# A change to a kernel

A Trainium2 kernel in Tile. Each change is traced through the code before it is run; then its result is given, and at the end why.

## The inputs

From the reference program:

~~~python
D_MODEL = 1024
BATCH = 1
SEQ = 512
DEPTH = 1
DEC_BATCH = 8
DEC_SEQ = 1
PAST_LEN = 4096
PAGE_SIZE = 128
M_HEADS = 4
M_HEAD_DIM = 128
M_WIDTH = M_HEADS * M_HEAD_DIM
M_CONV = 4
M_CHUNK = 64
N_HEADS = 8
N_KV_HEADS = 2
N_GROUP = N_HEADS // N_KV_HEADS
N_HEAD_DIM = 64
N_WIDTH = N_HEADS * N_HEAD_DIM
N_KV_WIDTH = 2 * N_KV_HEADS * N_HEAD_DIM
CMP_BLOCK = 32
CMP_STRIDE = 16
SLC_BLOCK = 64
N_SELECT = 16
WINDOW = 512
WIN_QBLOCK = 128
SEL_QBLOCK = 32
ATTN_SCALE = N_HEAD_DIM ** -0.5
REL_BUCKETS = 32
REL_MAX_DIST = 128
PEER_HEADS = 8
PEER_KEYS = 128
PEER_EXPERTS = PEER_KEYS * PEER_KEYS
PEER_QDIM = 256
PEER_TOPK = 16
PEER_TOKEN_BLOCK = 128
DN_ALPHA = (2 * DEPTH) ** 0.25
DN_BETA = (8 * DEPTH) ** -0.25
LN_EPS = 1e-5
NEG = -1e30
FORCE_SCORE = 1e4
IN_WIDTHS = (M_WIDTH, M_WIDTH, M_WIDTH, M_HEADS, M_HEADS, N_WIDTH, N_KV_WIDTH, N_KV_WIDTH, N_KV_WIDTH, 3 * N_HEADS, D_MODEL, D_MODEL)
IN_DIM = sum(IN_WIDTHS)
_first_inputs = setup_inputs
~~~

The reference program's inputs, by name, type and shape:

~~~text
x_prompt: float32 [1, 512, 1024]
x_sample: float32 [8, 1, 1024]
cache_cmp_kv: float32 [1, 320, 128, 2, 2, 64]
cache_slc_kv: float32 [1, 320, 128, 2, 2, 64]
page_table: int32 [8, 32]
state_win_kv: float32 [1, 8, 512, 2, 2, 64]
state_mlstm_C: float32 [1, 8, 4, 128, 128]
state_mlstm_n: float32 [1, 8, 4, 128]
state_mlstm_m: float32 [1, 8, 4]
state_mlstm_conv: float32 [1, 8, 3, 512]
w_in: float32 [1, 1024, 4896]
m_conv_w: float32 [1, 4, 512]
m_conv_b: float32 [1, 512]
m_wq: float32 [1, 4, 128, 128]
m_wk: float32 [1, 4, 128, 128]
m_gate_bias: float32 [1, 2, 4]
m_norm_g: float32 [1, 512]
cmp_pe: float32 [1, 2, 32, 64]
cmp_w1: float32 [1, 2, 2048, 64]
cmp_w2: float32 [1, 2, 64, 64]
rel_bias: float32 [32, 8]
w_up_m: float32 [1, 512, 1024]
w_up_n: float32 [1, 512, 1024]
w_out: float32 [1, 1024, 1024]
ln1_g: float32 [1, 1024]
ln1_b: float32 [1, 1024]
ln2_g: float32 [1, 1024]
ln2_b: float32 [1, 1024]
peer_wq: float32 [1, 1024, 2048]
peer_subkeys: float32 [1, 2, 128, 128]
peer_u: float32 [1, 16384, 1024]
peer_v: float32 [1, 16384, 1024]
~~~

## The kernel

This version passes the check below. Parts that the changes do not touch are left out, as marked.

~~~python
import math
from contextlib import ExitStack
import numpy as np
import concourse.bass as bass
import concourse.tile as tile
from concourse import mybir
F32 = mybir.dt.float32
FR = mybir.dt.float32r
I32 = mybir.dt.int32
U32 = mybir.dt.uint32
AF = mybir.ActivationFunctionType
OP = mybir.AluOpType
AX = mybir.AxisListType
PSUM = bass.MemoryType.PSUM
NT = 4
TP = 512
TS = 8
TA = TP + TS
HT = TA // 2
T0 = 128
TR = TA - T0
NEG = -1e30
NL, NR = 6, 3
# ... lines 24 to 30 stand in the diff
LN_EPS = 1e-5
ALPHA = 2.0 ** 0.25
KSC = 128 ** -0.5
def body(tc, I, O):
    nc = tc.nc
    V, A, T, G, S = nc.vector, nc.scalar, nc.tensor, nc.gpsimd, nc.sync
    def pool(stack, name, bufs=1, side="left"):
        return stack.enter_context(tc.tile_pool(name=name, bufs=bufs, side=side, reuse_waits="tile"))
    es = ExitStack()
    cst = pool(es, "cst")
    sm = pool(es, "sm", 3)
    dr = es.enter_context(tc.tile_pool(name="dr", bufs=1, space=bass.MemoryType.DRAM))
    banks, act = {}, {}
    def psum(stack, name, **n):
        banks.clear()
# ... lines 46 to 51 stand in the diff
    def copy(i, out, in_, scale=None):
        if i % 2 == 0:
            A.activation(out, in_, AF.Copy, scale=1.0 if scale is None else scale)
        elif scale is None:
            V.tensor_copy(out, in_)
        else:
            V.tensor_scalar(out, in_, scale, None, op0=OP.mult)
    def split(hi, lo, raw, gps=False):
        A.activation(hi, raw, AF.Copy)
        (G if gps else V).tensor_tensor(lo, raw, hi.bitcast(F32), op=OP.subtract)
    def gelu2(out, x, t):
        A.activation(t, x, AF.Square, scale=math.sqrt(0.044715))
        V.scalar_tensor_tensor(t, t, 1.0, x, op0=OP.add, op1=OP.mult)
        A.activation(t, t, AF.Tanh, scale=math.sqrt(2.0 / math.pi))
        V.scalar_tensor_tensor(out, t, 1.0, x, op0=OP.add, op1=OP.mult)
    ct = cst.tile([128, CONST_ARR.shape[1]], F32, name="consts")
    A.dma_start(ct, I["consts"])
    cc = {name: ct[0:p, o:o + n] for name, (p, o, n) in CONSTS.items()}
    ident = cc["ident"]
    ones = cst.tile([128, 128], F32, name="ones")
    V.memset(ones, 1.0)
    nhalf = cst.tile([128, 32], F32, name="nhalf")
    V.memset(nhalf, -0.5)
    gb = cst.tile([4, 2], F32, name="gb")
    A.dma_start(gb, I["gate_bias"])
    cwb = cst.tile([128, 4, 5], F32, name="cwb")
    A.dma_start(cwb, I["conv_wb"])
    esR = ExitStack()
    resA = pool(esR, "resA")
    mT = resA.tile([128, 4, TA], F32, name="mT")
    nT = resA.tile([128, 4, TA], F32, name="nT")
    x0 = resA.tile([128, 1024], F32, name="x0")
    esQ = ExitStack()
    resB = pool(esQ, "resB", 1, "right")
    esM = ExitStack()
    ap_ = pool(esM, "samp", 1, "right")
    qT = resB.tile([128, 4, TA], F32, name="qT")
    gsig = resB.tile([128, 5, 24], F32, name="gsig")
    esB = ExitStack()
    mp = pool(esB, "mp", 1, "right")
    esK = ExitStack()
    kp = pool(esK, "kp", 1, "right")
    esX = ExitStack()
    xp = pool(esX, "xp", 1, "right")
    esA = ExitStack()
    ring = pool(esA, "ring", 2, "right")
    def chunk(src, n=256):
        raw = ring.tile([128, 8, n], F32, name="wraw")
        S.dma_start(raw, src)
        hi = ring.tile([128, 8, n], FR, name="whi")
        lo = ring.tile([128, 8, n], FR, name="wlo")
        split(hi, lo, raw)
        return hi, lo
    turn = [0]
    def feat(w, x, o, m):
        turn[0] += 1
        q = [(pm, pt)[turn[0] % 2]() for a in range(2)]
        for k in range(8):
# ... lines 110 to 114 left out
    def tok(w, x, j):
        turn[0] += 1
        q = (pm, pt)[turn[0] % 2]()
# ... lines 118 to 123 left out
    X = [xp.tile([128, 8, TA], FR, name="x" + n) for n in ("hi", "lo")]
    esT = ExitStack()
    xr = pool(esT, "xr", 4, "right")
    raws = []
    for c in range(0, 8, 2):
        raw = xr.tile([128, 2, TA], F32, name="xraw")
        S.dma_start(raw, I["xT"][:, c:c + 2])
        raws.append(raw)
    for c in range(8):
        split(X[0][:, c], X[1][:, c], raws[c // 2][:, c % 2])
    esT.close()
# ... lines 135 to 147 left out
    def queries1():
        for c in range(2):
            w = chunk(I["w_main"][9 + c])
            for m in range(2):
                for a, q in enumerate(feat(w, X, m * 128, 128)):
                    copy(a, half(qT[:, 2 * c + m], a), q, -0.125)
                yield
    for _ in queries1():
        pass
    w = chunk(I["w_misc"], 88)
    for a, q in enumerate(feat(w, X, 0, 88)):
# ... lines 159 to 161 left out
    q = pt()
# ... lines 163 to 170 left out
    for a in range(2):
        for g in range(2):
            src = qT[g * 64:g * 64 + 64, :, TP:].rearrange("p (k i) b -> p k i b", k=2)
            for k in range(2):
                copy(k, qs[a * 64:a * 64 + 64, :, k, g::2].rearrange("p b i -> p i b"), src[:, k], -1.0)
    q = pd()
# ... lines 177 to 187 left out
    q = pd()
# ... lines 189 to 192 left out
    V.tensor_reduce(g3, t3, axis=AX.X, op=OP.add)
    esT = ExitStack()
    lt = pool(esT, "lt", 2, "right")
# ... lines 196 to 201 left out
    for o, n in ((0, 512), (512, 386)):
        oh = lt.tile([33, 512], F32, name="oh")
        A.dma_start(oh[:, :n], I["oneh_s"][:, o:o + n])
        q = pd()
# ... lines 206 to 211 left out
    ln = lt.tile([8, 640], F32, name="ln", bufs=1)
    for o, n in ((0, 512), (512, 128)):
        oh = lt.tile([33, 512], F32, name="oh")
        A.dma_start(oh[0:33, :n], I["oneh_p"][:, o:o + n])
        q = pd()
# ... lines 217 to 224 left out
    q = pd()
# ... lines 226 to 233 left out
    def project():
        for c in range(2):
            w = chunk(I["w_main"][c])
            for m in range(2):
                for a, q in enumerate(feat(w, X, m * 128, 128)):
                    copy(a, half(uT[:, 2 * c + m, 3:], a), q)
                yield
        for c in range(2):
            w = chunk(I["w_main"][2 + c])
            for j in range(5):
                q = tok(w, X, j)
                copy(j, vt[:q.shape[0], j, 2 * c:2 * c + 2, :128], q.rearrange("p (a b) -> p a b", a=2))
                yield
        for c in range(2):
            w = chunk(I["w_main"][4 + c])
            for j in range(5):
                q = tok(w, X, j)
# ... lines 251 to 254 left out
        for c in range(3):
            w = chunk(I["w_main"][6 + c])
            for j in range(5):
                q = tok(w, X, j)
# ... lines 259 to 266 left out
    def softmax_rows(sc, n):
        mx = sm.tile([64, 1], F32, name="mx1")
        su = sm.tile([64, 1], F32, name="su1")
        V.tensor_reduce(mx, sc[:, :n], axis=AX.X, op=OP.max, negate=True)
# ... lines 271 to 274 left out
    def new_value(acc, sc_col, br, first):
        pb = sm.tile([64, TS], F32, name="pb")
        V.tensor_scalar(pb, cc["maskb"], sc_col, None, op0=OP.mult)
        q = pd()
# ... lines 279 to 281 left out
        T.matmul(acc[:, 0:64], kv[br][0:TS, 4, 128:256], pn, start=first, stop=True, skip_group_check=True)
    def add_out(acc, dst, first=False):
        for k in range(2):
            o = dst[:, :, k]
            p = acc[k * 64:k * 64 + 64, 0:64].rearrange("p (b k g) -> p b k g", b=TS, k=2)[:, :, k]
            if first:
# ... lines 288 to 293 left out
    def compress(bs):
        for b in bs:
            q2 = [pc(), ebank()]
            for g in range(4):
                pg = cw.tile([128, 2048], F32, name="pg", bufs=2).rearrange("p (i a b c d) -> p i a b c d", i=8, a=8, b=2, c=2)
# ... lines 299 to 312 left out
            for c in range(2):
                qv = q2[c].rearrange("p (h n) -> p h n", h=2)
                t0 = cw.tile([64, 512], F32, name="hs", bufs=2).rearrange("p (h n) -> p h n", h=2)
# ... lines 316 to 319 left out
                q = pd()
# ... lines 321 to 330 left out
    def weave(main, *fill):
        due = [0.0] * len(fill)
        for _ in main:
            for i, (g, r) in enumerate(fill):
                due[i] += r
                while due[i] >= 1:
                    due[i] -= 1
                    next(g, 0)
    def chain(*gs):
        for g in gs:
            yield from g
    esT.close()
    for _ in project():
        pass
    esA.close()
    esX.close()
    pcp = pool(esK, "pcp", 1, "right")
    def prompt_compress():
        XT = pcp.tile([128, 2, 2, 256], F32, name="XT")
        for c in range(2):
            q = pt()
# ... lines 352 to 357 left out
        for c in range(2):
            qk = pm()[:, 0:64].rearrange("p (h n) -> p h n", h=2)
# ... lines 360 to 367 left out
            q = pm()
# ... lines 369 to 377 left out
    for _ in prompt_compress():
        pass
    esK.close()
    esC = ExitStack()
    at = pool(esC, "at")
    aw = pool(esC, "aw", 2)
# ... lines 384 to 387 left out
    for br in range(2):
        q = pt()
# ... lines 390 to 394 left out
    esW = ExitStack()
# ... lines 396 to 400 left out
    prf = cw.tile([128, 256], F32, name="hs", bufs=2)
# ... lines 402 to 406 left out
    mr = pool(esB, "mr", 1, "right")
    mw = pool(esB, "mw", 1, "right")
# ... lines 409 to 436 left out
    q = pt()
# ... lines 438 to 458 left out
    q = pt()
# ... lines 460 to 462 left out
    q = pt()
# ... lines 464 to 466 left out
    q = pt()
# ... lines 468 to 474 left out
    def head(h):
        c2 = mw.tile([128, TA], F32, name="c2")
        acc = mw.tile([128, TA], F32, name="acc")
        for part, n, at in ((0, TP, lambda j: uT[:, h, j:j + TP]),
                            (TP, TS, lambda j: cs0[:, h, j] if j < 3 else uT[:, h, 3 + TP:])):
# ... lines 480 to 488 left out
        for w, dst, sc in ((mwq, mq, 0.5), (mwk, mk, 0.5 * KSC)):
            for a in range(2):
                q = pm()
# ... lines 492 to 494 left out
        q = pm()
# ... lines 496 to 498 left out
        q = pt()
# ... lines 500 to 503 left out
        pmb = pm()
        T.matmul(pmb, cc["eye4"][:, h:h + 1].to_broadcast([4, 128]), nM, start=True, stop=True)
        sw = []
        for i in range(4):
# ... lines 508 to 512 left out
            q = pm()
            T.matmul(q[:, :n], mk[:, 128 * i:128 * i + 128], mq[:, 128 * i:TP], start=True, stop=True)
            V.tensor_tensor(D, q[:, :n], D, op=OP.mult)
            sw.append(D)
            yield
        for j in range(4):
            q = pt()
# ... lines 520 to 534 left out
        q = pt()
# ... lines 536 to 549 left out
        q = pt()
# ... lines 551 to 558 left out
        for a in range(2):
            q = pm()
# ... lines 561 to 570 left out
        q = pt()
# ... lines 572 to 592 left out
        q = pt()
        for j in range(5):
# ... lines 595 to 597 left out
            if j == 4:
                copy(h, mT[:, h, 0:TP], q)
                q = pt()
            T.transpose(q[:, (j % 4) * 128:(j % 4) * 128 + m], hh[:m, j], ident[0:m, 0:m])
        V.tensor_copy(mT[:, h, TP:], q[:, 0:TS])
    def heads():
        for h in range(4):
            yield from head(h)
        S.dma_start(O["n_sT"], n0)
    def window():
        sT = wp.tile([128, 4, 64], F32, name="wsT")
        psw = pc()
        def half_window(b, c, name):
            t = wp.tile([128, 512], F32, name=name, bufs=3).rearrange("p (i c) -> p i c", i=4)
# ... lines 612 to 616 left out
        for b in range(TS):
            wk = half_window(b, 0, "kg")
            q = pd()
# ... lines 620 to 622 left out
            KT = wp.tile([128, 512], F32, name="KT", bufs=2)
# ... lines 624 to 628 left out
        q = pd()
        for i in range(4):
            T.transpose(q[0:64, i * 128:(i + 1) * 128], sT[:, i], ident)
        sc = wp.tile([64, 1025], F32, name="sc")[:, 0:513]
# ... lines 633 to 636 left out
        q = pd()
# ... lines 638 to 641 left out
        acc = pc()
# ... lines 643 to 652 left out
    def tail():
        room = cw.tile([128, 2048], F32, name="pg", bufs=2)
        q = pd()
# ... lines 656 to 661 left out
        q = pd()
# ... lines 663 to 669 left out
        V.tensor_reduce(pss, chk.rearrange("p (j c) -> p j c", c=4), axis=AX.X, op=OP.add)
# ... lines 671 to 681 left out
        q = pd()
# ... lines 683 to 685 left out
        acc = pc()
# ... lines 687 to 691 left out
        q = pd()
# ... lines 693 to 696 left out
    for br in range(2):
        kn = ap_.tile([128, TS], F32, name=f"kn{br}")
        q = pd()
        T.transpose(q[:, 0:TS], kv[br + 1][0:TS, 4, 0:128], ident[0:TS, 0:TS])
        V.tensor_copy(kn, q[:, 0:TS])
        q = pd()
# ... lines 703 to 705 left out
        V.tensor_reduce(snew[:, br:br + 1], tn, axis=AX.X, op=OP.add)
        V.tensor_tensor(snew[:, br:br + 1], snew[:, br:br + 1], lines[:, 897:898], op=OP.add)
    def prompt_tiles(js):
        for j in js:
            tk = slice(j * 128, j * 128 + 128)
            nw = 8 * j + 7
            acc = po()
            q = pm()
            for m in range(4):
                T.matmul(q[:, m * 64:m * 64 + 64], qT[:, m, tk], kc[:, m // 2].rearrange("p a n -> p (a n)"), start=True, stop=True)
            sc = aw.tile([128, 8, 32], F32, name="scc")
            s_ = sc[:, :, 0:nw]
            o0 = 415 - 128 * j
            V.tensor_tensor(s_, q[:, 0:256].rearrange("p (h w) -> p h w", h=8)[:, :, 0:nw],
                            Bm[:, :, o0:o0 + 16 * (nw - 1) + 1:16], op=OP.add)
            mx = sm.tile([128, 8], F32, name="mx")
            V.tensor_reduce(mx, s_, axis=AX.X, op=OP.min)
            V.tensor_tensor(s_, s_, mx[:, :, None].to_broadcast([128, 8, nw]), op=OP.subtract)
            A.activation(s_, s_, AF.Exp, scale=-1.0)
            su = sm.tile([128, 8], F32, name="su")
            V.tensor_reduce(su, s_, axis=AX.X, op=OP.add)
            V.tensor_scalar(su, su, 1e-30, None, op0=OP.max)
            V.reciprocal(su, su)
            V.tensor_tensor(su, su, gsig[:, j, 0:8], op=OP.mult)
            if j == 0:
                V.tensor_scalar(su, su, cc["rowok"], None, op0=OP.mult)
            V.tensor_tensor(s_, s_, su[:, :, None].to_broadcast([128, 8, nw]), op=OP.mult)
            pT = aw.tile([32, 8, 128], F32, name="pTc", bufs=1)
            for a in range(2):
                q = pt()
                for h in range(4):
                    T.transpose(q[0:nw, h * 128:(h + 1) * 128], sc[:, 4 * a + h, 0:nw], ident)
                copy(a, pT[0:nw, 4 * a:4 * a + 4], q[0:nw].rearrange("p (h t) -> p h t", h=4))
            for a in range(2):
                T.matmul(acc[a * 64:a * 64 + 64], vc[0:nw, a], pT[0:nw, 4 * a:4 * a + 4].rearrange("p h t -> p (h t)"),
                         start=True, stop=False, skip_group_check=True)
            yield
            W = 128 * (j + 1)
            for h in range(8):
                b0 = (h % 2) * 64
                a = h // 4
                for br in range(2):
                    q = pm()
                    T.matmul(q[:, :W], qT[b0:b0 + 64, h // 2, tk], Kd[b0:b0 + 64, br, a, :W], start=True, stop=True)
                    sc = aw.tile([128, 512], F32, name="sc", bufs=3)
                    m2 = sm.tile([128, 2], F32, name="m2")
                    V.tensor_tensor_reduce(sc[:, :W], q[:, :W], Bm[:, h, 512 - W:], 1.0, 3e38, OP.add, OP.min, m2[:, 0:1])
                    A.activation(sc[:, :W], sc[:, :W], AF.Exp, bias=m2[:, 0:1], scale=-1.0, accum_out=m2[:, 1:2])
                    V.tensor_scalar(m2[:, 1:2], m2[:, 1:2], 1e-30, None, op0=OP.max)
                    V.reciprocal(m2[:, 1:2], m2[:, 1:2])
                    V.tensor_scalar(sc[:, :W], sc[:, :W], m2[:, 1:2], gsig[:, j, 8 * br + 8 + h:8 * br + 9 + h], op0=OP.mult, op1=OP.mult)
                    q = pt()
                    for i in range(j + 1):
                        T.transpose(q[:, i * 128:(i + 1) * 128], sc[:, i * 128:(i + 1) * 128], ident)
                    pT = aw.tile([128, 512], F32, name="pT")
                    copy(br, pT[:, :W], q[:, :W])
                    for i in range(j + 1):
                        T.matmul(acc[a * 64:a * 64 + 64, (h % 4) * 128:(h % 4) * 128 + 128], kv[br + 1][:, i, 128 + a * 64:192 + a * 64],
                                 pT[:, i * 128:(i + 1) * 128], start=False, stop=br == 1 and i == j, skip_group_check=True)
                    yield
            for a in range(2):
                for b in range(2):
                    copy(b, nT[b * 64:b * 64 + 64, 2 * a:2 * a + 2, tk],
                         acc[a * 64:a * 64 + 64].rearrange("p (i b t) -> p i b t", i=2, b=2)[:, :, b])
            act[f"tile{j}"] = True
    tiles = prompt_tiles(range(4))
# ... lines 772 to 783 stand in the diff
            t = scratch[0:16, at[0] - n:at[0]]
            return t if dtype == F32 else t.bitcast(dtype)
        ptf = small(32)
        pti = small(32, I32)
        t = I["page_table"]
        S.dma_start(pti, bass.AP(tensor=t.tensor, offset=t.offset, ap=[[32, 8], [0, 2], [1, 32]]))
        V.tensor_copy(ptf, pti)
        clf = small(16)
        V.tensor_scalar(clf, self_, 63.0, None, op0=OP.min)
        cli = small(16, I32)
        V.tensor_copy(cli, clf)
        hlf = small(16, I32)
        V.tensor_scalar(hlf, cli, 1, None, op0=OP.bitwise_and)
        V.tensor_scalar(cli, cli, 1, None, op0=OP.logical_shift_right)
        hff = small(16)
        V.tensor_copy(hff, hlf)
        V.tensor_copy(clf, cli)
        eq = small(512).rearrange("p (a b) -> p a b", a=16)
        V.tensor_tensor(eq, clf[:, :, None].to_broadcast([16, 16, 32]), cc["iota"][0:16, None, 0:32].to_broadcast([16, 16, 32]), op=OP.is_equal)
        V.tensor_tensor(eq, eq, ptf[:, None, :].to_broadcast([16, 16, 32]), op=OP.mult)
        row = small(16)
        V.tensor_reduce(row, eq, axis=AX.X, op=OP.add)
        V.tensor_scalar(row, row, 32.0, cc["h16"], op0=OP.mult, op1=OP.add)
        V.scalar_tensor_tensor(row, hff, 8.0, row, op0=OP.mult, op1=OP.add)
        rowx = small(128).rearrange("p (a b) -> p a b", a=16)
        V.tensor_tensor(rowx, row[:, :, None].to_broadcast([16, 16, 8]), cc["iota"][0:16, None, 0:8].to_broadcast([16, 16, 8]), op=OP.add)
        q = pd()
        T.transpose(q[:, 0:16], rowx.rearrange("p s t -> p (s t)"), ident[0:16, 0:16])
        V.tensor_copy(ridx, q[:, 0:16])
    def selected():
        sp = wp
        q = pd()
        T.matmul(q[0:64, 0:16], cc["selGT"], self_, start=True, stop=True)
        e62 = sp.tile([64, 16], F32, name="e62")
        V.tensor_scalar(e62, q[0:64, 0:16], 62.0, None, op0=OP.is_equal)
        sb = sp.tile([64, 8, 16, 8], F32, name="sb")
        dl = sp.tile([64, 64], F32, name="dl")
        V.tensor_scalar(dl, lines[:, 768:832], lines[:, 896:897], None, op0=OP.subtract)
        for t in range(8):
            V.tensor_tensor(sb[:, t], e62[:, :, None].to_broadcast([64, 16, 8]), dl[:, None, t * 8:t * 8 + 8].to_broadcast([64, 16, 8]), op=OP.mult)
        V.tensor_scalar(sb, sb, lines[:, 896:897], None, op0=OP.add)
        V.tensor_copy(sb[:, :, 1], lines[:, 832:896].rearrange("p (t g) -> p t g", t=8))
        V.memset(sb[:, :, 2], NEG)
        psw = pc()
        for bk in range(16):
            b, k = divmod(bk, 2)
            kg = sp.tile([128, 512], F32, name="kg", bufs=3)
            off = bass.IndirectOffsetOnAxis(ap=ridx[:, bk:bk + 1], axis=0)
            G.indirect_dma_start(out=kg, out_offset=None, in_=I["slc_k"], in_offset=off)
            yield
            q = pd()
            for i in range(4):
                T.transpose(q[:, i * 128:(i + 1) * 128], kg[:, i * 128:(i + 1) * 128], ident)
            KT = sp.tile([128, 512], F32, name="KT", bufs=2)
            copy(bk, KT, q)
            for t in range(4):
                T.matmul(psw.rearrange("p (t c) -> p t c", t=8)[:, 2 * t:2 * t + 2, bk * 4:bk * 4 + 4], KT[:, t * 128:(t + 1) * 128],
# ... lines 841 to 844 left out
        for a in range(2):
            q = pd()
            for i in range(4):
                T.transpose(q[0:64, i * 128:(i + 1) * 128], sT[:, 4 * a + i], ident)
            V.tensor_tensor(sc[:, a * 512:(a + 1) * 512], q[0:64], sb[:, 4 * a:4 * a + 4].rearrange("p t s g -> p (t s g)"), op=OP.add)
# ... lines 850 to 852 left out
        q = pd()
# ... lines 854 to 856 left out
        acc = pc()
        for bk in range(16):
            b, k = divmod(bk, 2)
            vg = sp.tile([128, 512], F32, name="vg", bufs=3)
# ... lines 861 to 868 left out
        acc = pc()
# ... lines 870 to 899 left out
    def choose(pw, s, m, H, ctag="cand"):
# ... lines 901 to 910 left out
        ci = pw.tile([128, 8, 16], U32, name="tci")
        for h in range(H):
            top16(sc[:m, h], ci[:m, h], cand[:m, h].rearrange("p a b -> p (a b)"))
            yield 2.0
        iif = pw.tile([128, 8, 2, 16], F32, name="iif")
        V.tensor_copy(iif[:m, :H], ii[:m, :H])
        cj = pw.tile([128, 8, 16], U32, name="cj")
        cf = pw.tile([128, 8, 16], F32, name="cf")
        ef = pw.tile([128, 2, 8, 16], F32, name="ef")
        io = cc["iota"][0:m, None, None, 0:16].to_broadcast([m, H, 16, 16])
        for p, (op, arg) in enumerate(((OP.logical_shift_right, 4), (OP.bitwise_and, 15))):
            V.tensor_scalar(cj[:m, :H], ci[:m, :H], arg, None, op0=op)
            V.tensor_copy(cf[:m, :H], cj[:m, :H])
            V.tensor_tensor(cand[:m, :H], cf[:m, :H, :, None].to_broadcast([m, H, 16, 16]), io, op=OP.is_equal)
            V.tensor_tensor(cand[:m, :H], cand[:m, :H], iif[:m, :H, p, None, :].to_broadcast([m, H, 16, 16]), op=OP.mult)
            V.tensor_reduce(ef[:m, p, :H], cand[:m, :H], axis=AX.X, op=OP.add)
            yield 5.0
        ga = pw.tile([128, 8, 16], F32, name="ga")
        V.tensor_tensor(ga[:m, :H], sc[:m, :H], sc[:m, :H, 0:1].to_broadcast([m, H, 16]), op=OP.subtract)
        A.activation(sc[:m, :H], ga[:m, :H], AF.Exp)
        su = pw.tile([128, 8], F32, name="tsu")
        V.tensor_reduce(su[:m, :H], sc[:m, :H], axis=AX.X, op=OP.add)
        V.reciprocal(su[:m, :H], su[:m, :H])
        V.tensor_tensor(ga[:m, :H], sc[:m, :H], su[:m, :H, None].to_broadcast([m, H, 16]), op=OP.mult)
        return ef, ga
    def ids(ef, ga, m, H, name):
        e2 = resA.tile([128, 16 * H], I32, name="ei" + name)
        g2 = resA.tile([128, 16 * H], F32, name="ga" + name)
        V.scalar_tensor_tensor(ef[:m, 0, :H], ef[:m, 0, :H], 128.0, ef[:m, 1, :H], op0=OP.mult, op1=OP.add)
        V.tensor_copy(e2[:m].rearrange("p (h k) -> p h k", h=H), ef[:m, 0, :H])
        V.tensor_copy(g2[:m].rearrange("p (h k) -> p h k", h=H), ga[:m, :H])
        return e2, g2
    def experts(ei, ga, x, m, n):
        def rows(table, use):
            due = []
            for i in range(n):
                r = ep.tile([128, 1024], F32, name="row", bufs=NR)
                G.indirect_dma_start(out=r[:m], out_offset=None, in_=I[table], in_offset=bass.IndirectOffsetOnAxis(ap=ei[:m, i:i + 1], axis=0))
                due.append((i, r))
                if len(due) == NR:
                    tc.keep_in_program_order(use(*due.pop(0)))
                yield
            for a in due:
                tc.keep_in_program_order(use(*a))
                yield
        at = resA.tile([128, 128], F32, name="at")
        def dot(i, r):
            junk = ep.tile([128, 1024], F32, name="acc")
            return V.scalar_tensor_tensor(junk[:m], r[:m], 1.0, x, op0=OP.mult, op1=OP.mult, accum_out=at[:m, i:i + 1])
        yield from rows("peer_u", dot)
        A.activation(at[:m, :n], at[:m, :n], AF.Gelu_apprx_tanh)
        V.tensor_tensor(at[:m, :n], at[:m, :n], ga[:m, :n], op=OP.mult)
        acc = ep.tile([128, 1024], F32, name="acc")
        def add(i, r):
            if i == 0:
                return V.tensor_scalar(acc[:m], r[:m], at[:m, 0:1], None, op0=OP.mult)
            return V.scalar_tensor_tensor(acc[:m], r[:m], at[:m, i:i + 1], acc[:m], op0=OP.mult, op1=OP.add)
# ... lines 968 to 983 stand in the diff
                    T.matmul(q, x[:, xi, 4 * a + k], w[wi][:, k], start=first and k == 0 and n == 0, stop=last and k == 3 and n == 2)
        def two(name):
            return e1.tile([128, 2, 8, 128], FR, name=name)
        xs = two("ex")
        raw = e1.tile([128, 8, 128], F32, name="emi")
        S.dma_start(raw, I["xT"][:, :, 0:T0])
        split(xs[:, 0], xs[:, 1], raw, True)
        S.dma_start(x0, I["x"][0:T0])
        yield
# ... lines 993 to 1007 stand in the diff
        mi = two("emi")
# ... lines 1009 to 1020 stand in the diff
            yield
        g1 = e1.tile([128, 2, 1024], F32, name="emo")
# ... lines 1023 to 1029 stand in the diff
            t = x0[:, c * 256:(c + 1) * 256]
            V.scalar_tensor_tensor(t, t, 2 * ALPHA, q, op0=OP.mult, op1=OP.add)
        layer_norm(x0, 128, g1[:, 0], g1[:, 1], 4 * LN_EPS)
# ... lines 1033 to 1039 stand in the diff
        yield
        qP = e1.tile([128, 16, 128], F32, name="emi")
# ... lines 1042 to 1061 stand in the diff
            yield
        esD.close()
        s0.append(s)
    s0 = []
    def choose0():
        ef, ga = yield from choose(ec, s0[0].rearrange("p (h c) k -> p h c k", c=2), 128, 8, "s")
# ... lines 1068 to 1077 stand in the diff
            v = lambda t: t.rearrange("p (k n) -> p k n", k=4)
            src = w[:, 4 * c:4 * c + 4]
        else:
            v = lambda t: t.rearrange("p (k n) -> p k n", k=8)
            src = w[c // 2][:, :, c % 2 * 128:c % 2 * 128 + 128]
        S.dma_start(v(raw), src)
        hi, lo = out or [ring.tile([128, 1024], FR, name="w" + x, bufs=3) for x in ("hi", "lo")]
        split(hi, lo, raw)
        return v(hi), v(lo)
    def featR(w, x, ks=range(8)):
        q = fbank()[:, 0:TR]
        for i, k in enumerate(ks):
            for ai, (wi, xi) in enumerate(((0, 0), (0, 1), (1, 0))):
                T.matmul(q, w[wi][:, k], x[xi][:, k], start=i == 0 and ai == 0, stop=i == len(ks) - 1 and ai == 2)
        return q
    def gate(c):
        ths.append([])
        for i in range(2):
            t = ring.tile([128, TR], F32, name=f"th{i}", bufs=NTH)
# ... lines 1097 to 1130 stand in the diff
        acc = yield from experts(*todo[0], x0, 128, 128)
        while "ln2" not in act:
            yield
        finish(0, [acc[:, 0:512], acc[:, 512:]], 128, O["y_p"][0:T0], acc)
        yield
        acc = yield from experts(*todo[1], act["xrep"], 64, 16)
        q = [pc(), pc()]
        for i in range(2):
            T.matmul(q[i][0:TS], cc["maskb"], acc[0:64, i * 512:(i + 1) * 512], start=True, stop=True)
        finish(4, [a[0:TS] for a in q], TS, O["y_s"])
    todo = []
    gen = gathered()
    def samples():
# ... lines 1144 to 1164 stand in the diff
    fbank = pm
    MO = [mf.tile([128, 8, TR], FR, name="mo" + n) for n in ("h", "l")]
    for k in range(8):
        split(MO[0][:, k], MO[1][:, k], (mT[:, k] if k < 4 else nT[:, k - 4])[:, T0:])
    x1 = x1p.tile([128, 4, 1024], F32, name="x1")
    S.dma_start(x1[:, 0:3], I["x"][T0:TP].rearrange("(j p) d -> p j d", p=128))
    S.dma_start(x1[0:TS, 3], I["x"][TP:])
    MI = [mf.tile([128, 8, TR], FR, name="mi" + n) for n in ("h", "l")]
    XN = []
    def up(c):
        w = cut(I["w_up"], c)
        for i in range(2):
            t = ths[c][i]
            V.scalar_tensor_tensor(t, t, 1.0, featR(w, MO, range(4 * i, 4 * i + 4)), op0=OP.add, op1=OP.mult)
        V.tensor_tensor(ths[c][0], ths[c][0], ths[c][1], op=OP.add)
        split(MI[0][:, c], MI[1][:, c], ths[c][0])
        yield
    def rest():
        for c in range(8):
            yield from up(c)
            if c + NTH < 8:
                yield from gate(c + NTH)
        g1, b1 = bcast(mf, "ln1_g"), bcast(mf, "ln1_b")
        XN[:] = [mx_.tile([128, 8, TR], FR, name="x" + n) for n in ("hi", "lo")]
        b6 = mf.tile([128, 4, 2, 6], F32, name="lb")
        def out(j, c, w):
            m = 128 if j < 4 else TS
            q = pm()[:m, :256]
            for k in range(8):
                for ai, (xi, wi) in enumerate(((0, 0), (1, 0), (0, 1))):
                    T.matmul(q, MI[xi][:, k, j * 128 - T0:j * 128 - T0 + m], w[k // 4][wi][:, k % 4],
                             start=k == 0 and ai == 0, stop=k == 7 and ai == 2)
            t = x1[:m, j - 1, c * 256:(c + 1) * 256]
            V.scalar_tensor_tensor(t, t, 2 * ALPHA, q, op0=OP.mult, op1=OP.add)
        for c in range(2):
            w = [cut(I["w_out"][c], a, True) for a in range(2)]
            for j in range(1, 5):
                out(j, c, w)
                yield
        w2 = [cut(I["w_out"][2], a, True) for a in range(2)]
        hold = [mf.tile([128, 8, TR], FR, name="mo" + n).rearrange("p k n -> p (k n)") for n in ("h", "l")]
        w3 = [cut(I["w_out"][3], a, True, [t[:, a * 1024:(a + 1) * 1024] for t in hold]) for a in range(2)]
        for j in range(1, 5):
            m = 128 if j < 4 else TS
            V.bn_stats(b6[:m, j - 1, 0], x1[:m, j - 1, 0:512])
        for j in (4, 1, 2, 3):
            out(j, 2, w2)
            yield
            out(j, 3, w3)
            m = 128 if j < 4 else TS
            x = x1[:m, j - 1]
            V.bn_stats(b6[:m, j - 1, 1], x[:, 512:])
            normed(x, b6[:, j - 1], m, 4 * LN_EPS)
            o = j * 128 - T0
            for a in range(2):
                h = slice(a * 512, a * 512 + 512)
                V.tensor_tensor(x[:, h], x[:, h], g1[:m, h], op=OP.mult)
                V.tensor_tensor(x[:, h], x[:, h], b1[:m, h], op=OP.add)
                q = pt()
                for k in range(4):
# ... lines 1225 to 1231 stand in the diff
    esG = ExitStack()
    qp = pool(esG, "qp", 1, "right")
    qP = qp.tile([128, 16, TR], F32, name="qP")
    skT = qp.tile([128, 2, 128], F32, name="skT")
    S.dma_start(skT, I["skT"])
    def queries():
        for c in range(8):
            for m in range(2):
                copy(m, qP[:, 2 * c + m], featR(cut(I["w_pq"], 2 * c + m), XN))
                yield
    weave(queries(), (gen, RQ))
    esA.close()
    esC = ExitStack()
    pw = pool(esC, "pw")
    def scores(j):
        m = 128 if j < 4 else TS
        s = pw.tile([128, 16, 128], F32, name="s")
        for c in range(4):
            q = pm()
            for i in range(4):
                hp = 4 * c + i
                T.matmul(q[:m, i * 128:(i + 1) * 128], qP[:, hp, j * 128 - T0:j * 128 - T0 + m], skT[:, hp % 2], start=True, stop=True)
            copy(0, s[:m, 4 * c:4 * c + 4], q[:m].rearrange("p (i k) -> p i k", i=4))
        return s
    ND = TP - T0
    gd = dr.tile([16, 128, ND, 8], F32, name="gd")
    ad = dr.tile([NS, 128, ND], F32, name="ad")
    def spread(j, ef, ga):
        kT = []
        for i, t in enumerate((ef[:, 0], ef[:, 1], ga)):
            q = pt()
            T.transpose(q[:, 0:128], t.rearrange("p h k -> p (h k)"), ident)
            d = pw.tile([128, 128], F32, name=f"kT{i}")
            copy(i, d, q[:, 0:128])
            kT.append(d)
        for n0 in range(0, 128, 16):
            st = pw.tile([128, 16, 16, 8], F32, name="st", bufs=2)
            for n1 in range(n0, n0 + 16, 4):
                q = pm()
                a4 = pw.tile([128, 4, 128], F32, name="a4", bufs=2)
                V.tensor_tensor(a4, cc["iota"][:, None, :].to_broadcast([128, 4, 128]),
                                kT[1][:, n1:n1 + 4, None].to_broadcast([128, 4, 128]), op=OP.is_equal)
                for n in range(n1, n1 + 4):
                    b1 = pw.tile([128, 128], F32, name="b1", bufs=8)
                    V.tensor_scalar(b1, cc["iota"], kT[0][:, n:n + 1], kT[2][:, n:n + 1], op0=OP.is_equal, op1=OP.mult)
                    T.matmul(q[:, (n - n1) * 128:(n - n1 + 1) * 128], a4[:, n - n1], b1, start=True, stop=True)
                A.activation(st[:, :, n1 - n0:n1 - n0 + 4].rearrange("p g n a -> p n g a"),
                             q.rearrange("p (n g a) -> p n g a", n=4, a=8), AF.Copy)
                yield 1.3
            S.dma_start(gd[:, :, j * 128 + n0 - T0:j * 128 + n0 - T0 + 16].rearrange("g p n a -> p g n a"), st)
    def stage_a(i):
        raw = yp.tile([128, 8, 128], F32, name="uraw", bufs=2)
        S.dma_start(raw, I["peer_uT"][i])
        hi = yp.tile([128, 8, 128], FR, name="uhi", bufs=3)
        lo = yp.tile([128, 8, 128], FR, name="ulo", bufs=3)
        split(hi, lo, raw)
        q = pc()
        for k in range(8):
            for n, (w, x) in enumerate(((hi, XN[0]), (hi, XN[1]), (lo, XN[0]))):
                T.matmul(q[:, :ND], w[:, k], x[:, k, 0:ND], start=k == 0 and n == 0, stop=k == 7 and n == 2)
        g = yp.tile([128, ND], F32, name="act", bufs=NL)
# ... lines 1293 to 1297 left out
    def stage_b(i):
# ... lines 1299 to 1302 left out
        raw = bp.tile([128, 1024], F32, name="vraw", bufs=4)
        S.dma_start(raw, I["peer_v"][i * 128:(i + 1) * 128])
        v = [bp.tile([128, 1024], FR, name="v" + x) for x in ("hi", "lo")]
        split(v[0], v[1], raw)
        if i < NS:
            w = bp.tile([128, ND], F32, name="wl", bufs=4)
            S.dma_start(w, ad[i])
        else:
            w = act.pop(i)
        V.tensor_tensor(w, w, act["g"][:, :, i % 8], op=OP.mult)
        W = [bp.tile([128, ND], FR, name="w" + x) for x in ("hi", "lo")]
        split(W[0], W[1], w)
# ... lines 1315 to 1319 left out
    def finish(j, acc, m, out, y=None):
        if y is None:
            y = ep.tile([128, 1024], F32, name="row", bufs=NR)
# ... lines 1323 to 1327 left out
    def pick():
        for j in (4, 1, 2, 3):
            s = scores(j)
            if j < 4:
                ef, ga = yield from choose(pw, s.rearrange("p (h c) k -> p h c k", c=2), 128, 8)
                yield 0.0
                yield from spread(j, ef, ga)
            else:
# ... lines 1336 to 1339 left out
                todo.append(ids(*(yield from choose(pw, s64, 64, 1)), 64, 1, "s"))
    xrep = yp.tile([64, 1024], F32, name="xrep", bufs=1)
    for i in range(2):
        q = pc()
# ... lines 1344 to 1347 left out
    for c in pick():
        us += c
        ug += c
        while ug > CGG:
            ug -= CGG
            next(gen, 0)
# ... lines 1354 to 1357 left out
    esC.close()
    esG.close()
    esB = ExitStack()
# ... lines 1361 to 1363 left out
    accs = [[(pm if 2 * t + h < 4 else pt)() for h in range(2)] for t in range(ND // 128)]
    while na < NS:
# ... lines 1366 to 1368 left out
    for i in range(128):
# ... lines 1370 to 1374 left out
        while us > CG:
            us -= CG
            next(gen, 0)
    for _ in gen:
        pass
    for j in range(1, 4):
        finish(j, accs[j - 1], 128, O["y_p"][j * 128:(j + 1) * 128])
    esB.close()
    esY.close()
    esP.close()
    esE.close()
    esR.close()
    esS.close()
    es.close()
# ... lines 1389 to 1428 left out
def prep(inputs):
# ... lines 1430 to 1433 left out
    d["xT"] = x.T.reshape(8, 128, TA).transpose(1, 0, 2)
# ... lines 1435 to 1466 left out
    pc = i["cache_cmp_kv"][0]
    n = pc.shape[0]
    d["cmp_pool"] = pc.reshape(n, 8, 8, 2, 2, 2, 64).transpose(0, 3, 6, 2, 4, 5, 1).reshape(n, 128, 256)
# ... lines 1470 to 1482 left out
def kernel(**inputs):
    import concourse.bacc as _bacc
    from concourse.bass_utils import run_bass_kernel_spmd as _run
# ... lines 1486 to 1503 left out
~~~

## The check

Each version is built for the chip and then run in the instruction-level simulator with its race detector on. The run must end, and the outputs must be finite and agree with the reference within bounds. A version can fail by a data race, a semaphore race, a deadlock, NaN or inf, wrong values, a read of memory that it has not written, or a refusal by the build. The simulator fills memory that was never written with NaN and refuses most reads of bytes that still belong to an earlier tile. Tile gives a tile its slot at its first write; tiles of one tag take their slots in the order in which the code first writes them, while other ready work may be reordered; a deadlock over slots is found when the kernel is built.

## Change 1, to the kernel above

~~~diff
--- before.py
+++ after.py
@@ -24,7 +24,7 @@
 NS = 120
 CA, CG, CGG = 2.1, 1.1, 3
 R2B, R2T = 2.0, 1.5
-RE, RS, RG, RC = 3, 0.7, 0.1, 0.6
+RS, RG = 1.0, 0.2
 RW, RQ = 1.8, 1.6
 NSP = 4
 NTH = 5
@@ -46,6 +46,12 @@
         banks.update(n, pool=stack.enter_context(tc.tile_pool(name=name, bufs=1, space=PSUM, reuse_waits="tile")))
     def bank(tag):
         return lambda: banks["pool"].tile([128, 512], F32, name=tag, bufs=banks[tag])
+    def cycle(*of):
+        of = list(of)
+        def take():
+            of.append(of.pop(0))
+            return of[-1]()
+        return take
     pm, pt, pc, pd, po, ebank = (bank(n) for n in ("pm", "pt", "pc", "pd", "po", "pe"))
     esS = ExitStack()
     psum(esS, "ps", pm=2, po=1, pt=2, pc=1, pd=1, pe=1)
@@ -772,12 +778,12 @@
     cgen = chain(compress(range(TS)), tail())
     weave(heads(), (cgen, R2B), (tiles, R2T))
     weave(cgen, (tiles, R2T / R2B))
-    while "tile0" not in act:
-        next(tiles)
+    for _ in tiles:
+        pass
     esB.close()
     esW.close()
     def rows_of_blocks():
-        scratch = ec.tile([128, 2048], F32, name="s")
+        scratch = wp.tile([64, 8, 16, 8], F32, name="sb").rearrange("p a b c -> p (a b c)")
         at = [0]
         def small(n, dtype=F32):
             at[0] += n
@@ -968,16 +974,12 @@
         yield from rows("peer_v", add)
         return acc
     def early():
+        tbank = cycle(ebank, po)
         esD = ExitStack()
-        e2 = pool(esD, "e2", 2)
         e1 = pool(esD, "e1")
         def pieces(src):
             for a in range(2):
-                raw = e2.tile([128, 4, 256], F32, name="wraw")
-                S.dma_start(raw, src[:, 4 * a:4 * a + 4])
-                w = [e2.tile([128, 4, 256], FR, name="w" + x) for x in ("hi", "lo")]
-                split(*w, raw)
-                yield a, w
+                yield a, cut(src, a, True)
         def part(q, a, w, x, first, last):
             for k in range(4):
                 for n, (xi, wi) in enumerate(((0, 0), (1, 0), (0, 1))):
@@ -993,15 +995,13 @@
         th = []
         for c in range(4):
             for i in range(2):
-                q = ebank()[:, 0:256]
+                q = tbank()[:, 0:256]
                 for a, w in pieces(I["w_main"][11 + 4 * i + c]):
                     part(q, a, w, xs, a == 0, a == 1)
                     yield
-                t = e2.tile([128, 256], F32, name=f"eth{i}", bufs=4)
+                t = e1.tile([128, 256], F32, name=f"eth{i}", bufs=4)
                 A.activation(t, q, AF.Tanh, scale=0.5)
                 th.append(t)
-        while "tile0" not in act:
-            yield
         mo = two("emo")
         for i, t in enumerate((mT, nT)):
             split(mo[:, 0, 4 * i:4 * i + 4], mo[:, 1, 4 * i:4 * i + 4], t[:, :, 0:T0])
@@ -1009,12 +1009,12 @@
         for c in range(4):
             t0, t1 = th[2 * c:2 * c + 2]
             for a, w in pieces(I["w_up"][c]):
-                q = ebank()[:, 0:256]
+                q = tbank()[:, 0:256]
                 part(q, a, w, mo, True, True)
                 V.scalar_tensor_tensor(th[2 * c + a], th[2 * c + a], 1.0, q, op0=OP.add, op1=OP.mult)
                 yield
             G.tensor_tensor(t0, t0, t1, op=OP.add)
-            q = ebank()
+            q = tbank()
             for m in range(2):
                 T.transpose(q[:, m * 128:(m + 1) * 128], t0[:, m * 128:(m + 1) * 128], ident)
             split(mi[:, 0, 2 * c:2 * c + 2], mi[:, 1, 2 * c:2 * c + 2], q[:, 0:256].rearrange("p (m t) -> p m t", m=2))
@@ -1023,7 +1023,7 @@
         for i, n in enumerate(("ln1_g", "ln1_b")):
             S.dma_start(g1[:, i], I[n].partition_broadcast(128))
         for c in range(4):
-            q = ebank()[:, 0:256]
+            q = tbank()[:, 0:256]
             for a, w in pieces(I["w_out"][c]):
                 part(q, a, w, mi, a == 0, a == 1)
                 yield
@@ -1033,7 +1033,7 @@
         yield
         xs = two("ex")
         for a in range(2):
-            q = ebank()
+            q = tbank()
             for k in range(4):
                 T.transpose(q[:, k * 128:(k + 1) * 128], x0[:, (4 * a + k) * 128:(4 * a + k + 1) * 128], ident)
             split(xs[:, 0, 4 * a:4 * a + 4], xs[:, 1, 4 * a:4 * a + 4], q.rearrange("p (k n) -> p k n", k=4))
@@ -1042,20 +1042,20 @@
         skT = e1.tile([128, 2, 128], F32, name="eskT")
         S.dma_start(skT, I["skT"])
         for c in range(8):
-            q = ebank()[:, 0:256]
+            q = tbank()[:, 0:256]
             for a, w in pieces(I["w_pq"][c]):
                 part(q, a, w, xs, a == 0, a == 1)
                 yield
-            t = e2.tile([128, 256], F32, name=f"eth{c % 2}", bufs=4)
+            t = e1.tile([128, 256], F32, name=f"eth{c % 2}", bufs=4)
             copy(c, t, q)
-            q = ebank()
+            q = tbank()
             for m in range(2):
                 T.transpose(q[:, m * 128:(m + 1) * 128], t[:, m * 128:(m + 1) * 128], ident)
             copy(c + 1, qP[:, 2 * c:2 * c + 2], q[:, 0:256].rearrange("p (m t) -> p m t", m=2))
         yield
         s = ec.tile([128, 16, 128], F32, name="s")
         for c in range(4):
-            q = ebank()
+            q = tbank()
             for i in range(4):
                 T.matmul(q[:, i * 128:(i + 1) * 128], qP[:, 4 * c + i], skT[:, i % 2], start=True, stop=True)
             copy(0, s[:, 4 * c:4 * c + 4], q.rearrange("p (i k) -> p i k", i=4))
@@ -1068,10 +1068,7 @@
         todo.append(ids(ef, ga, 128, 8, "0"))
     X, ths = [], []
     esA = ExitStack()
-    free = [ebank, pc, pd]
-    def fbank():
-        free.append(free.pop(0))
-        return free[-1]()
+    fbank = cycle(pm, pt)
     def cut(w, c, halves=False, out=None):
         raw = ring.tile([128, 1024], F32, name="wraw", bufs=3)
         if halves:
@@ -1097,34 +1094,6 @@
             A.activation(t, featR(cut(I["w_main"][11 + 4 * i:15 + 4 * i], c), X), AF.Tanh, scale=0.5)
             ths[c].append(t)
             yield
-    def late():
-        nonlocal ep, mx_, ring
-        yield from early()
-        for _ in tiles:
-            pass
-        esC.close()
-        for _ in sgen:
-            pass
-        ep = pool(esE, "ep")
-        mx_ = pool(esE, "mix")
-        ring = pool(esA, "ringm")
-        X[:] = [mx_.tile([128, 8, TR], FR, name="x" + n) for n in ("hi", "lo")]
-        for c in range(0, 8, 2):
-            raw = ring.tile([128, 1024], F32, name="wraw", bufs=3)[:, 0:2 * TR].rearrange("p (a n) -> p a n", a=2)
-            S.dma_start(raw, I["xT"][:, c:c + 2, T0:])
-            split(X[0][:, c:c + 2], X[1][:, c:c + 2], raw)
-        yield
-        g = chain(*(gate(c) for c in range(NTH)))
-        due = 0
-        for _ in choose0():
-            due += RC
-            if due >= 1:
-                due -= 1
-                next(g, 0)
-            yield
-        yield from g
-    ep = mx_ = None
-    esE = ExitStack()
     def gathered():
         while not todo:
             yield
@@ -1144,21 +1113,34 @@
         rows_of_blocks()
         yield from window()
         yield from selected()
-        esL.close()
+    esC.close()
+    esE = ExitStack()
+    mx_ = pool(esE, "mix")
+    ring = pool(esA, "ringm")
     esK = ExitStack()
-    ec = pool(esK, "ec", 1, "right")
+    ec = pool(esK, "ec")
     esL = ExitStack()
     wp = pool(esL, "wp", 1, "right")
-    first, sgen = late(), samples()
-    weave(tiles, (first, RE), (sgen, RS), (gen, RG))
-    weave(first, (sgen, RS / RE), (gen, RG / RE))
-    esK.close()
+    X[:] = [mx_.tile([128, 8, TR], FR, name="x" + n) for n in ("hi", "lo")]
+    for c in range(0, 8, 2):
+        raw = ring.tile([128, 1024], F32, name="wraw", bufs=3)[:, 0:2 * TR].rearrange("p (a n) -> p a n", a=2)
+        S.dma_start(raw, I["xT"][:, c:c + 2, T0:])
+        split(X[0][:, c:c + 2], X[1][:, c:c + 2], raw)
+    sgen = samples()
+    g = chain(*(gate(c) for c in range(NTH)))
+    weave(early(), (sgen, RS), (g, RG))
+    for _ in sgen:
+        pass
+    for _ in g:
+        pass
+    esL.close()
     esM.close()
     esQ.close()
     esS.close()
     esS = ExitStack()
     psum(esS, "ps2", pm=4, pt=2, pc=2)
     esP = ExitStack()
+    ep = pool(esP, "ep", 1, "right")
     x1p = pool(esP, "x1p", 1, "right")
     esF = ExitStack()
     mf = pool(esF, "mixf", 1, "right")
@@ -1225,7 +1207,8 @@
                     T.transpose(q[:, k * m:(k + 1) * m], x[:, (4 * a + k) * 128:(4 * a + k + 1) * 128], ident[0:m, 0:m])
                 split(XN[0][:, 4 * a:4 * a + 4, o:o + m], XN[1][:, 4 * a:4 * a + 4, o:o + m], q[:, 0:4 * m].rearrange("p (k n) -> p k n", k=4))
             yield
-    weave(rest(), (gen, RW))
+    weave(rest(), (chain(choose0(), gen), RW))
+    esK.close()
     esF.close()
     esY = ExitStack()
     yp = pool(esY, "yp", 2, "right")
~~~

### Trace

1. The diff, hunk by hunk.
 - Constants: `RE, RC` go, `RS, RG = 1.0, 0.2`.
 - `cycle` is added: a rotating choice among PSUM bank tags.
 - All of `tiles` is drained before `esB.close()`.
 - `scratch` moves from `ec` tag `s` to `wp` tag `sb`.
 - `early`: pool `e2` goes, weights come from `cut` in `ring`, banks from `cycle(ebank, po)`, `eth` tiles from `e1`, and the `tile0` wait goes.
 - `fbank = cycle(pm, pt)`.
 - `late` goes. Its pools `mix` and `ringm` open at body level, `ec` goes to the left side, `ep` goes to the right under `esP`.
 - `weave(early(), (sgen, RS), (g, RG))`, then drains.
 - `weave(rest(), (chain(choose0(), gen), RW))`, then `esK.close()`.

2. Scratch size. `sb` is [64, 8, 16, 8], which is 1024 fp32 per partition, where 2048 stood. `small` takes 32, 32, 16, 16, 16, 16, 512, 16 and 128, which is 784. The last slice is `scratch[0:16, 656:784]`, inside 1024, and 16 partitions fit in 64. `selected` allocates `sb` again with one buffer. The last reader of `scratch` is the transpose of `rowx`, before `V.tensor_copy(ridx, ...)`. That precedes `selected` in program order, so the second `sb` waits for a release that can come. Closed.

3. Does closing `esC` before `samples` take away something it reads? `esC` holds `at` and `aw`, opened after `project()`. `kv` is read while `Kd` and the sample tiles are built and is filled by the projections, before `at` exists; `lines` and `qs` are likewise in use earlier. The removed `late` also closed `esC` and only then drained `sgen`. The pool lines are partly left out, but nothing printed puts a sample operand into `at` or `aw`.

4. PSUM. `ps` has pm=2, po=1, pt=2, pc=1, pd=1, pe=1, eight banks. During the new weave `early` uses pe and po, `samples` uses pc and pd, `gate` uses pm and pt. `tiles` is exhausted, so no `acc` from `po` is live. In `early` each `q` is fully consumed before the same tag is needed two calls later: with tags [pe, po], call 1 takes po's turn after one rotation, call 2 takes pe, call 3 po again, after the first `q` was read by Tanh. TensorE's accumulation group in a bank starts with `start=a == 0 and k == 0 and n == 0` and no other group is open in that bank meanwhile, which is what the Trainium skill's PSUM page asks. Closed.

5. `cut(src, a, True)`: `src` is [128, 8, 256] and `w[:, 4 * c:4 * c + 4]` is [128, 4, 256], 1024 elements, matching `raw`. `part` reads `w[wi][:, k]` for k in 0..3. The ring has 3 buffers for each tag that `cut` takes. `early` and `gate` both consume `w` directly after the cut, so no slot is held while three others are requested. `eth0` and `eth1` have 4 buffers each, and `th` keeps 4 of each. In the `w_pq` loop the fifth `eth` reuses one whose last reader, the transpose in the mix loop, is earlier. Closed.

6. Pool order. Left: `mix`, `ringm`, `ec`, then `e1` in `early`, closed by `esD.close()`. `esK.close()` comes before `esA.close()`, so the left side stays a stack. Right: `wp` closes before `samp` and `resB`; then `ep`, `x1p`, `mixf`, closed as `esF`, later `esY`, then `esP`. `ep` is bound before any expert code runs, since `gen` is first advanced inside the weave of `rest`. Closed.

7. Space during `rest`. In bytes per partition: `mix` 25,088; `ringm` 36,864 + 15,680; `ep` 16,384; `x1p` 16,384; `mixf` about 58,560; `resA` about 22,400; printed parts of `ec` 12,320. That is about 203,700, against roughly 212,992 usable by the SBUF page. `consts`, `sm` and part of `choose` are left out, so the exact total cannot be formed. Tight, not shown to overflow.

8. The new filler: `weave(rest(), (chain(choose0(), gen), RW))`. How far does it get? `rest` yields 8 times from `up`, 3 gates of 2 each give 6, two `w_out` columns give 8, and the last loop gives 2 × 4 = 8: 30 yields. With RW = 1.8 that is about 54 calls of `next`. `choose` prints 8 + 2 yields, plus those in the left-out lines 901 to 910; for 16 rows at one yield each that would be about 27. `gen` has then been entered through `yield from g` and stands inside `experts`.

9. Can `gen` finish there? `experts` on `todo[0]` with n = 128 yields over 128 times for `peer_u` alone, and then `while "ln2" not in act` waits for a later phase. So `gen` is suspended when `weave` returns.

10. What happens to the suspended chain? The object `chain(choose0(), gen)` is a temporary: only the argument tuple `fill` and the local `g` of `weave` hold it. When `weave` returns, the last reference goes, and Python closes the generator. It is suspended at `yield from g` in `chain`, and closing a generator suspended in `yield from` closes the inner generator first. The inner one is `gen`. Is `gen` safe because the body still names it? No: the name keeps the object alive, but the object has been closed, with `experts` and `rows` under it.

11. Effects. `weave(queries(), (gen, RQ))` calls `next(gen, 0)`, which returns the default 0 silently. The calls in `pick` and in the block loop do the same, and `for _ in gen: pass` ends at once. So these lines are never traced: `finish(0, ..., O["y_p"][0:T0], acc)` and `finish(4, ..., O["y_s"])`. The final loop `for j in range(1, 4): finish(j, ...)` writes only rows 128 to 511 of `y_p`. Nothing else printed writes rows 0 to 127 or `y_s`.

12. Had the left-out part of `choose` so many yields that `choose0` did not end within 54 calls, would that help? Closing the chain would then close `choose0`, `ids(..., "0")` would not run, and `todo[0]` would be the sample entry with 64 partitions while `gathered` takes it with m = 128. That fails too. The printed rates point to step 11.

13. Is there an earlier stop? The abandoned expert work leaves up to three gathered `row` tiles without a reader. Later `row` tiles only follow their writes. No deadlock follows, and the run reaches its end.

14. Weighing. The closed generator is certain on every schedule, since it happens while the code is traced. `y_p[0:128]` and all of `y_s` stay unwritten, and memory never written holds NaN in the simulator. No instruction reads those bytes, so the finding appears when the outputs are tested for finiteness. The space in step 7 is a lesser risk. The forecast is NaN in the outputs, with wrong finite values as the alternative if output buffers start otherwise.

Verdict before the run: it produces NaN or inf (chance of passing: 5 in 100).

### Result

The version produced NaN or inf.

~~~text
output 0 (1, 512, 1024): relative error nan (under 2e-2 is asked for); farthest at (0, 0, 0): nan for -10.62181568145752; 131072 of 524288 elements are not finite
output 1 (8, 1, 1024): relative error nan (under 2e-2 is asked for); farthest at (0, 0, 0): nan for 3.9046905040740967; 8192 of 8192 elements are not finite
output 2 (1, 1, 512, 2, 2, 64): relative error 4.303e-07 (under 2e-2 is asked for); farthest at (0, 0, 429, 0, 0, 16): 2.0219919681549072 for 2.0219955444335938
output 3 (1, 8, 1, 2, 2, 64): relative error 4.314e-07 (under 2e-2 is asked for); farthest at (0, 4, 0, 0, 0, 20): -2.8988430500030518 for -2.89884090423584
output 4 (1, 1, 512, 2, 2, 64): relative error 4.311e-07 (under 2e-2 is asked for); farthest at (0, 0, 111, 0, 0, 27): 0.33186304569244385 for 0.33186638355255127
output 5 (1, 8, 1, 2, 2, 64): relative error 4.300e-07 (under 2e-2 is asked for); farthest at (0, 2, 0, 0, 1, 10): 1.4744946956634521 for 1.4744926691055298
output 6 (1, 1, 512, 2, 2, 64): relative error 4.320e-07 (under 2e-2 is asked for); farthest at (0, 0, 172, 1, 1, 63): 1.0755082368850708 for 1.0755047798156738
output 7 (1, 8, 512, 2, 2, 64): relative error 1.903e-08 (under 2e-2 is asked for); farthest at (0, 0, 511, 1, 0, 1): 3.344702959060669 for 3.344705104827881
output 8 (1, 1, 4, 128, 128): relative error 3.337e-06 (under 2e-2 is asked for); farthest at (0, 0, 3, 7, 19): 0.26585185527801514 for 0.2658551037311554
output 9 (1, 8, 4, 128, 128): relative error 1.601e-06 (under 2e-2 is asked for); farthest at (0, 2, 3, 42, 25): -0.26373612880706787 for -0.26373833417892456
output 10 (1, 1, 4, 128): relative error 1.517e-06 (under 2e-2 is asked for); farthest at (0, 0, 3, 15): -1.3992854356765747 for -1.3992879390716553
output 11 (1, 8, 4, 128): relative error 1.532e-06 (under 2e-2 is asked for); farthest at (0, 5, 0, 111): 0.18357470631599426 for 0.18357551097869873
[cut]
~~~

## Trying a fix

Steps 10 and 11 hold. Output 0's 131072 non-finite elements are 128 × 1024, the rows of `finish(0, ...)`; output 1's 8192 are all of `y_s`, from `finish(4, ...)`. The repair keeps one named chain alive and ends `choose0` before `esK.close()`.

~~~diff
--- before.py
+++ after.py
@@ -1208,5 +1208,8 @@
                 split(XN[0][:, 4 * a:4 * a + 4, o:o + m], XN[1][:, 4 * a:4 * a + 4, o:o + m], q[:, 0:4 * m].rearrange("p (k n) -> p k n", k=4))
             yield
-    weave(rest(), (chain(choose0(), gen), RW))
+    gen = chain(choose0(), gen)
+    weave(rest(), (gen, RW))
+    while not todo:
+        next(gen)
     esK.close()
     esF.close()
~~~

The name `gen` now holds the outer chain, so later calls resume `experts` and, with the last loop, reach both missing `finish` calls. The `while not todo` loop ends `choose0` before `ec` closes, whatever lines 901 to 910 yield. The gathers start later than in the passing version, so new code is traced beside the block loop: a slot deadlock or a wrong value there is possible but unlikely, since its pools stay open and its banks are unchanged. Chance of passing: 87 in 100.

The patched version passed the check.

The run confirms that one named chain suffices; the patched version was not run on a chip. It cures the fault and keeps the change's overlap and filler rate. The `while not todo` loop is likely never entered, because the failing run implies that `choose0` ended inside `weave`. The other partly advanced fillers, `cgen`, `tiles`, `sgen` and `g`, already have names, so no other printed place needs mending.

## Why change 1 failed

The deciding rule is Python's, applied to the code, and no skill page: when the last reference to a suspended generator goes, it is closed, and so is whatever it delegates to. Before the change `gen` was passed to `weave` directly, and `choose0` ran inside `late`, held by the name `first`. A chip would be harmed too: the program lacks the instructions that write those outputs, whatever those buffers hold (not run).

The trace in hindsight. The forecast was right. Step 10 decided it, with step 11 naming the lost stores.

Step 4 is false: "call 1 takes po's turn after one rotation, call 2 takes pe". `cycle` moves `ebank` to the end and returns it, so calls 1, 2, 3 give pe, po, pe; alternation still holds. Its condition `start=a == 0 and k == 0 and n == 0` is also wrong for the `w_up` loop, where `part(q, a, w, mo, True, True)` starts a group for each `a`; each of those groups has its own `q`, so no partial sum is lost.

Step 5 is false on `eth1`: "last reader, the transpose in the mix loop". The transpose reads only `t0`; `t1` is last read by `G.tensor_tensor(t0, t0, t1`.

Step 13 is false: "up to three gathered `row` tiles". `due` is popped at length 3 before each yield, leaving two at most.

Step 8's 27 guesses at left-out yields. The failing run reaching its outputs settles step 7's space doubt and rules out step 12: a `choose0` cut short would leave `todo` without the second entry that `todo[1]` needs. The patched version passes with the whole expert work traced.

To carry over. When a change wraps a long-lived generator in a temporary `yield from` chain that a helper advances only part-way, check who holds the wrapper afterwards: dropping it closes the inner generator, and `next(gen, 0)` hides the missing work.
